# A change to a kernel

A Trainium2 kernel in raw Bass for eight cores. Each change is traced through the code before it is run; then its result is given, and at the end why.

## The inputs

From the reference program:

~~~python
D_MODEL = 1024
BATCH = 1
SEQ = 1024
DEPTH = 1
N_POOL_GROUPS = 4
POOL_WINDOWS = (2, 4, 8, 16)
D_POOL = D_MODEL // 2
POOL_GROUP_DIM = D_POOL // N_POOL_GROUPS
HEAD_DIM = 64
D_ATTN = D_MODEL - D_POOL
N_HEADS = D_ATTN // HEAD_DIM
D_MIX = D_POOL + D_ATTN
D_IN = D_POOL + 3 * D_ATTN
D_FF = ((8 * D_MODEL // 3 + 255) // 256) * 256
CONV_WIDTH = 3
Q_BLOCK = 128
N_MOD = 6
EPS = 1e-6
kernel_name = "hybrid_pool_stickbreaking_convffn_adaln"
_drawn_inputs = setup_inputs
def setup_inputs(seed: int = 0) -> dict:
    key = jax.random.key(seed)
    ks = jax.random.split(key, 20)
    f32 = jnp.float32
    n = lambda k, shape, s: jax.random.normal(k, shape, f32) * s
    return {
        "x": n(ks[0], (BATCH, SEQ, D_MODEL), 1.0),
        "c": n(ks[1], (BATCH, D_MODEL), 1.0),
        "ada_w": n(ks[2], (DEPTH, D_MODEL, N_MOD * D_MODEL), 0.5 * D_MODEL ** -0.5),
        "ada_b": n(ks[3], (DEPTH, N_MOD * D_MODEL), 0.02),
        "norm1_g": 1.0 + n(ks[4], (DEPTH, D_MODEL), 0.05),
        "w_in": n(ks[5], (DEPTH, D_MODEL, D_IN), D_MODEL ** -0.5),
        "pool_w": n(ks[6], (DEPTH, N_POOL_GROUPS, POOL_GROUP_DIM, POOL_GROUP_DIM), POOL_GROUP_DIM ** -0.5),
        "pool_b": n(ks[7], (DEPTH, N_POOL_GROUPS, POOL_GROUP_DIM), 0.02),
        "pool_scale": 1.0 + n(ks[8], (DEPTH, D_POOL), 0.1),
        "q_norm_g": 1.0 + n(ks[9], (DEPTH, HEAD_DIM), 0.05),
        "k_norm_g": 1.0 + n(ks[10], (DEPTH, HEAD_DIM), 0.05),
        "attn_out_g": 1.0 + n(ks[11], (DEPTH, N_HEADS, HEAD_DIM), 0.05),
        "w_out": n(ks[12], (DEPTH, D_MIX, D_MODEL), D_MIX ** -0.5),
        "norm2_g": 1.0 + n(ks[13], (DEPTH, D_MODEL), 0.05),
        "w_up": n(ks[14], (DEPTH, D_MODEL, 2 * D_FF), D_MODEL ** -0.5),
        "conv_w": n(ks[15], (DEPTH, CONV_WIDTH, 2 * D_FF), CONV_WIDTH ** -0.5),
        "conv_b": n(ks[16], (DEPTH, 2 * D_FF), 0.02),
        "w_down": n(ks[17], (DEPTH, D_FF, D_MODEL), D_FF ** -0.5),
    }
def setup_inputs(seed=0):
    import zlib
    import numpy as np
    out = dict(_drawn_inputs(seed))
    spreads = {}
    factors = {'norm1_g': 3.821,
     'pool_b': 8.0,
     'pool_scale': 3.098,
     'q_norm_g': 8.0,
     'k_norm_g': 8.0,
     'attn_out_g': 5.294,
     'norm2_g': 3.852,
     'conv_b': 8.0}
    for name, (base, spread) in spreads.items():
        noise = np.random.default_rng([zlib.crc32(name.encode()), seed]).standard_normal(out[name].shape)
        drawn = base * np.exp(spread * noise) if base else spread * noise
        out[name] = __import__('jax').numpy.asarray(drawn.astype(out[name].dtype))
    for name, factor in factors.items():
        out[name] = (out[name] * factor).astype(out[name].dtype)
    return out
~~~

## The kernel

This version passes the check below. Parts that the changes do not touch are left out, as marked.

~~~python
from contextlib import ExitStack
import numpy as np
import concourse.bass as bass
from concourse import mybir
F32 = mybir.dt.float32
F32R = mybir.dt.float32r
BF16 = mybir.dt.bfloat16
U32 = mybir.dt.uint32
ALU = mybir.AluOpType
ACT = mybir.ActivationFunctionType
AXIS = mybir.AxisListType
P = 128
CORES = 8
S = 1024
D = 1024
KT = D // P
DP = 512
GROUPS = 4
POOL_WINDOWS = (2, 4, 8, 16)
HEADS, HD = 8, 64
PAIRS = HEADS * HD // P
DFF = 2816
FT = DFF // P
NB = S // P
CONV_HALO = 2
HALO = 18
Q = P + CONV_HALO
OWN = P + HALO
QOFF = HALO - CONV_HALO
EPS = 1e-6
MASKED = -1e30
ABS_BITS = 0x7FFFFFFF
CH = 1024
HALF = 512
UNIT_HEADS = ((0, 3), (3, 6), (6, 8))
UNIT_COLS = tuple((a * Q, b * Q) for a, b in UNIT_HEADS)
NU = len(UNIT_HEADS)
SCALE1, SHIFT1, GATE1, SHIFT2, SCALE2, GATE2 = range(6)
ADA_ORDER = (1, 0, 2, 3, 4, 5)
QUARTERS, GATE2_STEPS = 4, 3
KEYS_FIRST, VALUES_FIRST = (1, 2, 3, 4, 0), 3
EARLY = len(KEYS_FIRST)
X_ORDER = (1, 2, 0, 3, 4, 5, 6, 7)
X_NTH = {b: n + 1 for n, b in enumerate(X_ORDER)}
K_NTH = {b: n + 1 for n, b in enumerate(KEYS_FIRST + (5, 6, 7))}
KBUFS = 5
XBUFS = 5
X_HOME = {**{b: (b, XBUFS + b) for b in range(EARLY)}, 5: (0, 1), 6: (2, 3), 7: (4, XBUFS + 4)}
FILL = [(kind, b, k) for kind, b in (("k", 5), ("v", 5), ("k", 6), ("v", 6), ("k", 7), ("v", 7)) for k in range(KT)]
FILL_TO = {1: (5, 10), 2: (15, 20), 3: (25, 30), 4: (34, 39), 5: (44, 48)}
POOL_IN = 1
DOWN_LAG = 2
SUMS_IN = ((16, 17), (18, 19, 20, 21), (22, 23, 24, 25), (26, 27, 28, 29), (30, 31, 32, 33), (34, 35, 36, 37), (38, 39), ())
OUT_FIRST = 3
KEY_ROWS_IN = ((2,), (3, 4), (5,), (6,), (), (7,), (), ())
VALUE_ROWS_IN = ((0, 1), (2, 3), (4,), (5,), (6,), (7,), (), ())
GATE2_IN = {6: 0, 9: 1, 12: 2, 15: 3}
FIRST = (("c", KT), ("ident", P))
PAR = (("expmask", NB), ("valid", 1), ("ada_b", 5 * KT), ("n1", KT), ("n2", KT), ("pool_b", GROUPS), ("pool_s", GROUPS),
       ("out_g", PAIRS), ("q_g", 1), ("k_g", 1), ("conv_w", 3 * 2 * FT), ("conv_b", 2 * FT))
TAB = (("headavg", P), ("keep", Q), ("invcnt", GROUPS * Q))
TAB2 = (("tri", P), ("mask0", Q), ("mask1", Q))
def columns_of(fields):
    cols, end = {}, 0
    for name, n in fields:
        cols[name] = slice(end, end + n)
        end += n
    return cols, end
FIRST_COL, FIRST_END = columns_of(FIRST)
PAR_COL, PAR_END = columns_of(PAR)
TAB_COL, TAB_END = columns_of(TAB)
# ... lines 72 to 81 left out
        s += [("ada", n) for n in SUMS_IN[b]]
    s += [("out", m) for m in range(OUT_FIRST)] + [("ada", n) for n in SUMS_IN[6]]
    s += [("out", m) for m in range(OUT_FIRST, KT)]
    for f in range(FT):
        s += [("gate", f), ("val", f), ("down", f)]
        if f % 2 and f < 2 * QUARTERS:
            s += [("gate2", f - 1), ("gate2", f)]
    return s
STREAM = weight_stream()
ROWS_IN = ("x", "xr")
RING0 = 5
RING1 = 16
def hybrid_layer(nc, w, cb, xb, xr, xo, first, par, tab, tab2, g2b, pw, out):
    with ExitStack() as ctx:
        base = (nc.sbuf_base + 31) // 32 * 32
        top = [base]
        def at(name, shape, dt, off):
            return nc.alloc_sbuf_tensor_at(name, shape, dt, offset=off)
        def take(nbytes):
            off = top[0]
            top[0] = (off + nbytes + 31) // 32 * 32
            assert top[0] <= 229368, top[0]
            return off
        def new(name, shape, dt=F32):
            n = 4 if dt != BF16 else 2
            for d in shape[1:]:
                n *= d
            return at(name, shape, dt, take(n))
        first_sb, par_sb, tab_sb = new("first", [P, FIRST_END]), new("params", [P, PAR_END]), new("tables", [P, TAB_END])
        ones = new("ones", [P, P])
        tri, negones = new("tri_r", [P, P], F32R), new("negones", [P, P], F32R)
        zeros_b, ident_b = new("zeros_b", [P, 512], BF16), new("ident_b", [P, P], BF16)
        mask_b = [new(f"mask_b{b}", [P, Q], BF16) for b in range(2)]
        c_act, c_row = new("c_act", [P, KT]), new("c_row", [P, D])
        mod_sum = new("mod_sum", [P, 5 * KT])
        modc = new("modc", [P, 5 * KT])
        gain = new("gain", [P, 2 * KT])
        qk_gain = new("qk_gain", [P, 1])
        x_own = new("x_own", [P, KT, OWN])
        ring = [new(f"ring{j}", [P, CH]) for j in range(RING0)]
        kv_at = take(4 * KT * HALF * 4)
        wk_hi, wk_lo, wv_hi, wv_lo = (at(name, [P, KT, HALF], F32R, kv_at + KT * HALF * 4 * j)
                                      for j, name in enumerate(("wk_hi", "wk_lo", "wv_hi", "wv_lo")))
        ring += [at(f"ring{RING0 + j}", [P, CH], F32, kv_at + 4 * CH * j) for j in range(RING1)]
        x_at = take(2 * XBUFS * KT * P * 4)
        x_buf = lambda name, j, shape, dt, off=0: at(name, shape, dt, x_at + 4 * KT * P * j + off)
        x_hi = [x_buf(f"x_hi{b}", X_HOME[b][0], [P, KT, P], F32R) for b in range(NB)]
        x_lo = [x_buf(f"x_lo{b}", X_HOME[b][1], [P, KT, P], F32R) for b in range(NB)]
        v_rows = [x_buf(f"v_rows{b}", XBUFS + b % 4, [P, HALF], F32, HALF * 4 * (b // 4)) for b in range(NB)]
        h_at = take(4 * KT * OWN)
        h_own, mix = at("h_own", [P, KT, OWN], F32, h_at), at("mix", [P, KT, Q], F32, h_at)
        sq = at("sq", [P, KT, OWN], F32, h_at)
        win_a = at("win_a", [P, GROUPS, OWN], F32, h_at)
        win_b = at("win_b", [P, GROUPS, OWN], F32, h_at + 4 * GROUPS * OWN)
        xss, rstd_x = new("xss", [P, NB]), new("rstd_x", [P, NB])
        shift_b = new("shift_b", [P, 2 * HALF])
        q_pad = new("q_pad", [P, HEADS, Q])
        k_at = take(KBUFS * HALF * 4)
        k_rows = [at(f"k_rows{j}", [P, HALF], F32, k_at + HALF * 4 * j) for j in range(KBUFS)]
        kn_at = take(2 * HALF * 4)
        kn = [at(f"kn{j}", [P, HALF], F32, kn_at + HALF * 4 * j) for j in range(2)]
        ksq = kn
        kT_at = take(2 * HALF * 4)
        kT = [at(f"kT{j}", [P, HALF], F32, kT_at + HALF * 4 * j) for j in range(2)]
        ksum, krstd = new("ksum", [P, HEADS]), new("krstd", [P, HEADS])
        shift_sum = [at("shift_sum_k", [P, HALF], F32, k_at), at("shift_sum_v", [P, HALF], F32, kT_at + HALF * 4)]
        rstd_own = at("rstd_own", [P, OWN], F32, kT_at + HALF * 4)
        tab2_sb = at("tables2", [P, TAB2_END], F32, kn_at + HALF * 4)
        u_cols = new("u_cols", [P, GROUPS, OWN])
        z_at = take(8 * HEADS * Q * 4)
        zbuf = lambda name, j, dt=F32: at(name, [P, HEADS * Q], dt, z_at + HEADS * Q * 4 * j)
        soft, loss, later, attn = zbuf("soft", 0), zbuf("loss", 1), zbuf("later", 2), zbuf("attn", 3)
        loss_hi, loss_lo = zbuf("loss_hi", 4, F32R), zbuf("loss_lo", 5, F32R)
        later_hi, later_lo = zbuf("later_hi", 6, F32R), zbuf("later_lo", 7, F32R)
        ring += [at(f"w_key{j}", [P, CH], F32, z_at + 4 * CH * j) for j in range(KT // 2)]
        ring += [at(f"w_query{j}", [P, CH], F32, z_at + 4 * CH * (KT // 2 + j)) for j in range(KT // 2)]
        qsq = at("qsq", [P, PAIRS * Q], F32, z_at)
        wpool, gate2_b = x_buf("wpool", 0, [P, GROUPS, P], F32), x_buf("gate2_b", 2, [P, D], F32)
        acc = [x_buf(f"gate2_acc{j}", 3, [P, 2, 256], F32, 2048 * j) for j in range(2)]
        osq = x_buf("osq", XBUFS + 4, [P, PAIRS * Q], F32)
        x2T, h2 = zbuf("x2T", 0), zbuf("h2", 1)
        sq2 = zbuf("sq2", 2)
        x2_rows = at("x2_rows", [P, D], F32, z_at + HEADS * Q * 4 * 3)
        out_rows = at("out_rows", [P, D], F32, z_at + HEADS * Q * 4 * 4)
        rstd2 = at("rstd2", [P, Q], F32, z_at + HEADS * Q * 4 * 5)
        wd_hi = [x_buf(f"wd_hi{n}", j, [P, D], F32R) for n, j in enumerate((0, 1, 4))]
        wd_lo = [x_buf(f"wd_lo{n}", XBUFS + j, [P, D], F32R) for n, j in enumerate((0, 1, 4))]
        ffn_at = z_at + HEADS * Q * 4 * 6
        ffn = lambda name, j, n=2, dt=F32: [at(f"{name}{i}", [P, P], dt, ffn_at + 4 * P * (j + i)) for i in range(n)]
        cgate, cval, silu, ff = ffn("cgate", 0), ffn("cval", 2), ffn("silu", 4), ffn("ff", 6)
        ff_hi, ff_lo = ffn("ff_hi", 8, 1 + DOWN_LAG, F32R), ffn("ff_lo", 9 + DOWN_LAG, 1 + DOWN_LAG, F32R)
        ps = ctx.enter_context(nc.psum_tensor("ps", [P, 8, 512], F32))
        KP, VP, KTB, Z0, O0 = 0, 1, 2, 3, 6
        def c_(name, a=0, b=None):
            t, sl = ((par_sb, PAR_COL[name]) if name in PAR_COL else (tab_sb, TAB_COL[name]) if name in TAB_COL else
                     (first_sb, FIRST_COL[name]))
            return t[:, sl.start + a:(sl.stop if b is None else sl.start + b)]
        def bc(ap, shape, axis):
            return ap.unsqueeze(axis).broadcast_to(shape)
        ident, headavg = c_("ident"), c_("headavg")
        def sem(name):
            return ctx.enter_context(nc.semaphore(name))
        s_cb, s_first = sem("c_rows_in"), sem("first_in")
        s_par, s_avg, s_tab, s_tab2 = sem("params_in"), sem("head_average_in"), sem("tables_in"), sem("copied_tables_in")
        s_xo, s_g2b, s_pw, s_out = (sem("x_own_in"), sem("gate2_bias_in"), sem("pool_weights_in"), sem("rows_stored"))
        s_ring = [sem(f"ring_in{j}") for j in range(len(ring))]
        s_fill, s_later0, s_setup = sem("fills_done"), sem("later_cleared"), sem("constants_ready")
        s_cact, s_crow = sem("c_act_ready"), sem("c_row_ready")
        s_adasum, s_g2sum = sem("modulation_summed"), sem("gate2_summed")
        s_gain, s_shift, s_mod, s_g2 = (sem("gain_ready"), sem("shift_ready"), sem("modulation_ready"),
                                        sem("gate2_piece_ready"))
        s_sq, s_ms, s_msread, s_rstd = (sem("own_squares_ready"), sem("own_mean_squares_ready"),
                                        sem("own_mean_squares_read"), sem("own_rstd_ready"))
        s_ownnorm, s_hown = sem("own_x_normed"), sem("h_own_ready")
        s_xhi, s_xlo = sem("x_hi_ready"), sem("x_split")
        s_xsq, s_rstdln, s_rstdx = sem("row_squares_summed"), sem("row_rstd_half"), sem("row_rstd_ready")
        s_wkhi, s_wklo, s_wvhi, s_wvlo = (sem("wk_hi_ready"), sem("wk_split"), sem("wv_hi_ready"), sem("wv_split"))
        s_shk, s_shv = sem("shift_products_k_summed"), sem("shift_products_v_summed")
        s_shps, s_shb = sem("shift_row_in_psum"), sem("shift_row_ready")
        s_qk, s_used = sem("q_products"), sem("u_weights_used")
        s_qsq, s_qms, s_qrstd, s_qpad, s_ucols = (sem("q_squared"), sem("q_mean_squares"), sem("q_rstd"), sem("q_ready"),
                                                  sem("u_ready"))
        s_k, s_v, s_kev, s_vev = sem("k_in_psum"), sem("v_in_psum"), sem("k_rows_ready"), sem("v_rows_ready")
        s_kraw, s_vraw = sem("k_raw_out_of_psum"), sem("v_raw_out_of_psum")
        s_ksq, s_ksum, s_krstd, s_kn = sem("k_squared"), sem("k_square_sums"), sem("k_rstd"), sem("k_normed")
        s_kturn, s_kT = sem("k_turned"), sem("kT_ready")
        s_z, s_abs, s_exp, s_ln, s_loss = (sem("scores_ready"), sem("abs_ready"), sem("exp_ready"), sem("softlog_ready"),
                                           sem("loss_ready"))
        s_losshi, s_losslo, s_laterhi, s_laterlo = (sem("loss_hi_ready"), sem("loss_lo_ready"), sem("later_hi_ready"),
                                                    sem("later_lo_ready"))
        s_later, s_e, s_attn, s_av = sem("later_ready"), sem("exponent_ready"), sem("attn_ready"), sem("attn_used")
        s_pool, s_pooled, s_y, s_mixp = (sem("pool_step"), sem("pooled_ready"), sem("pool_map_in_psum"),
                                         sem("pool_mix_ready"))
        s_osq, s_oms, s_orstd, s_mixo = sem("o_squared"), sem("o_mean_squares"), sem("o_rstd"), sem("o_mix_ready")
        s_proj, s_x2, s_sq2, s_ms2, s_rstd2, s_h2a, s_h2 = (
            sem("out_proj_in_psum"), sem("x2_ready"), sem("x2_squared"), sem("x2_mean_squares"), sem("x2_rstd"),
            sem("h2_scaled"), sem("h2_ready"))
        s_xturn, s_xrows = sem("x2_turned"), sem("x2_rows_ready")
        s_gate, s_val = sem("gate_in_psum"), sem("val_in_psum")
        s_cbase, s_ctap, s_conv = sem("conv_base_ready"), sem("conv_tap_added"), sem("conv_ready")
        s_silu, s_ff, s_ffhi, s_fflo = sem("silu_ready"), sem("ff_ready"), sem("ff_hi_ready"), sem("ff_lo_ready")
        s_wdhi, s_wdlo, s_down = sem("wd_hi_ready"), sem("wd_split"), sem("down_used")
        s_fin, s_rows = sem("ffn_gated"), [sem(f"out_quarter{j}_ready") for j in range(QUARTERS)]
        s_dchain = sem("vector_chain")
        slot_of, fill_of, prev_in = {}, {}, {}
        kv_end = STREAM.index(("out", OUT_FIRST))
        W_SLOT = RING0 + RING1
        fills, holder, n_ring = [0] * len(ring), {}, 0
        for n, chunk in enumerate(STREAM):
            if chunk[0] == "wk":
                j = W_SLOT + chunk[1]
            elif chunk[0] == "q":
                j = W_SLOT + KT // 2 + chunk[1]
            elif n < kv_end:
                j = n_ring % RING0
                n_ring += 1
            else:
                m = (n - kv_end) % (RING0 + RING1)
                j = RING0 + m if m < RING1 else (n_ring + m - RING1) % RING0
            slot_of[chunk], prev_in[chunk] = j, holder.get(j)
# ... lines 242 to 244 left out
        def arrived(chunk):
            return s_ring[slot_of[chunk]], fill_of[chunk]
# ... lines 247 to 256 left out
        def raw(chunk, k=None):
            t = ring[slot_of[chunk]]
            return t[:, :] if k is None else t[:, P * k:P * k + P]
        def half_of(kind, k):
            return raw((kind, k // 2))[:, HALF * (k % 2):HALF * (k % 2) + HALF]
        def flat(ap):
            return ap.rearrange("p a b -> p (a b)")
        def uc(g):
            return slice(*UNIT_COLS[g])
        def zps(g):
            a, b = UNIT_COLS[g]
            return ps[:, Z0 + g, 0:b - a]
        def k_ps(b):
            return ps[:, (Z0 + 2, VP, O0, O0 + 1, KP)[b] if b < EARLY else KP, :]
        def v_ps(b):
            return ps[:, (VP, O0, O0 + 1, KP)[b] if b < 4 else VP, :]
        def proj_ps(m):
            return ps[:, KP + m // 3, Q * (m % 3):Q * (m % 3) + Q]
        def y_ps(g):
            return ps[:, VP if g < 3 else KP, Q * (g % 3):Q * (g % 3) + Q]
        def quarter(j):
            return slice(256 * j, 256 * j + 256)
        def residual(engine, j):
            cols = quarter(j)
            return engine.tensor_tensor(out_rows[:, cols], out_rows[:, cols], x2_rows[:, cols], ALU.add)
        def x_cols(b):
            if b == 0:
                return x_own[:, :, HALO:], x_hi[0][:, :, :], x_lo[0][:, :, :]
            return raw(("x", b)), flat(x_hi[b][:, :, :]), flat(x_lo[b][:, :, :])
        def up_ps(f, half):
            return ps[:, Z0 + f % 3 if half == 0 else (KTB, O0, O0 + 1)[f % 3], 0:Q]
        gate2_tile = {j: f for f, j in GATE2_IN.items()}
        def gate2_ps(f):
            return ps[:, (KTB, O0, O0 + 1)[f % 3], 256:512]
# ... lines 291 to 331 left out
        def _(pool):
# ... lines 333 to 337 left out
            def chained(ins):
                ins.then_inc(s_pool, 1)
                steps[0] += 1
                pool.wait_ge(s_pool, steps[0])
            def pooling():
# ... lines 343 to 353 left out
                for win, g0 in ((a, 0), (b, 1)):
                    chained(g_.tensor_tensor(win[:, g0::2, QOFF:], win[:, g0::2, QOFF:], inv[:, g0::2, :], ALU.mult))
                    g_.tensor_tensor(u[:, g0::2, QOFF:], win[:, g0::2, QOFF:], u[:, g0::2, QOFF:],
                                     ALU.subtract).then_inc(s_pooled, 1)
            def gate2_sums(j):
                a, summed = acc[j % 2], GATE2_STEPS * j
# ... lines 360 to 379 left out
            for b in range(NB - 1):
                for g in range(NU):
                    pool.wait_ge(s_loss, NU * b + g + 1)
                    if b:
                        pool.wait_ge(s_laterlo, NU * (b - 1) + g + 1)
                    g_.tensor_tensor(later[:, uc(g)], later[:, uc(g)], loss[:, uc(g)], ALU.add).then_inc(s_later, 1)
                if b == POOL_IN:
                    pooling()
# ... lines 388 to 397 left out
        def _(act):
# ... lines 399 to 402 left out
            def wk_high(k):
                act.wait_ge(*arrived(("wk", k // 2)))
                act.wait_ge(s_gain, k + 1)
                a_.activation(wk_hi[:, k, :], half_of("wk", k), ACT.Identity, scale=gain[:, k:k + 1]).then_inc(s_wkhi, 1)
            def wv_high(k):
                act.wait_ge(*arrived(("wv", k // 2)))
                a_.activation(wv_hi[:, k, :], half_of("wv", k), ACT.Identity, scale=gain[:, k:k + 1]).then_inc(s_wvhi, 1)
            def x_high(b):
                if b == 0:
                    act.wait_ge(s_xo, 16)
                else:
                    act.wait_ge(*arrived(("x", b)))
                if b >= EARLY:
                    act.wait_ge(s_v, {5: 2, 6: 4, 7: 5}[b])
                src, hi, _ = x_cols(b)
                a_.activation(hi, src, ACT.Identity).then_inc(s_xhi, 1)
            def own_squares():
                a_.activation(sq[:, :, :], x_own[:, :, :], ACT.Square).then_inc(s_sq, 1)
            def own_rstd():
                act.wait_ge(s_ms, 1)
                a_.activation(rstd_own[:, :], ps[:, KTB, 0:OWN], ACT.Ln, bias=EPS, scale=1.0 / D).then_inc(s_msread, 1)
                act.wait_ge(s_msread, 1)
                a_.activation(rstd_own[:, :], rstd_own[:, :], ACT.Exp, scale=-0.5).then_inc(s_rstd, 1)
            def own_tile(k):
                act.wait_ge(s_ownnorm, 1)
                act.wait_ge(s_shift, k + 1)
                n = KT * SHIFT1 + k
                a_.activation(h_own[:, k, :], h_own[:, k, :], ACT.Identity, scale=gain[:, k:k + 1],
                              bias=modc[:, n:n + 1]).then_inc(s_hown, 1)
            def row_rstd(b):
                act.wait_ge(*arrived(("xr", b)))
                a_.activation(raw(("xr", b)), raw(("xr", b)), ACT.Square, accum_out=xss[:, b:b + 1]).then_inc(s_xsq, 1)
                act.wait_ge(s_xsq, b + 1)
                a_.activation(rstd_x[:, b:b + 1], xss[:, b:b + 1], ACT.Ln, bias=EPS, scale=1.0 / D).then_inc(s_rstdln, 1)
                act.wait_ge(s_rstdln, b + 1)
                a_.activation(rstd_x[:, b:b + 1], rstd_x[:, b:b + 1], ACT.Exp, scale=-0.5).then_inc(s_rstdx, 1)
            def shift_row(half):
                act.wait_ge(s_shps, half + 1)
                a_.activation(shift_b[:, HALF * half:HALF * half + HALF], ps[:, KTB, :], ACT.Identity).then_inc(s_shb, 1)
            def query_squares():
                act.wait_ge(s_qk, KT)
                for bank, n, lo in ((Z0, 3 * Q, 0), (Z0 + 1, Q, 3 * Q)):
                    a_.activation(qsq[:, lo:lo + n], ps[:, bank, 0:n], ACT.Square).then_inc(s_qsq, 1)
            def query_rstd():
                for j, (bank, n, lo) in enumerate(((Z0 + 2, 3 * Q, 0), (KTB, Q, 3 * Q))):
                    act.wait_ge(s_qms, j + 1)
                    a_.activation(qsq[:, lo:lo + n], ps[:, bank, 0:n], ACT.Ln, bias=EPS).then_inc(s_qrstd, 1)
                act.wait_ge(s_qrstd, 2)
                a_.activation(qsq[:, :], qsq[:, :], ACT.Exp, scale=-0.5).then_inc(s_qrstd, 1)
            def pooled_input(j, bank, a, b):
                act.wait_ge(s_used, (3, 4)[j])
                a_.activation(u_cols[:, a:b, :], ps[:, bank, 0:(b - a) * OWN].rearrange("p (g t) -> p g t", t=OWN),
                              ACT.Identity).then_inc(s_ucols, 1)
            def key_raw(b):
                act.wait_ge(s_k, K_NTH[b])
                a_.activation(k_rows[b][:, :], k_ps(b), ACT.Identity).then_inc(s_kraw, 1)
            def value_raw(b):
                act.wait_ge(s_v, b + 1)
                a_.activation(v_rows[b][:, :], v_ps(b), ACT.Identity).then_inc(s_vraw, 1)
            def key_squares(b):
                act.wait_ge(s_kev, b + 1)
                if b == 1:
                    act.wait_ge(s_setup, 6)
                if b >= 2:
                    act.wait_ge(s_kturn, b - 1)
                a_.activation(ksq[b % 2][:, :], k_rows[b % KBUFS][:, :], ACT.Square).then_inc(s_ksq, 1)
            def key_rstd(b):
                act.wait_ge(s_ksum, b + 1)
                if b:
                    act.wait_ge(s_kn, b)
                a_.activation(krstd[:, :], ksum[:, :], ACT.Ln, bias=EPS, scale=1.0 / HD).then_inc(s_krstd, 1)
                act.wait_ge(s_krstd, 2 * b + 1)
                a_.activation(krstd[:, :], krstd[:, :], ACT.Exp, scale=-0.5).then_inc(s_krstd, 1)
            def key_cols(b):
                act.wait_ge(s_kturn, b + 1)
                if b >= 2:
                    act.wait_ge(s_z, NU * (b - 1))
                a_.activation(kT[b % 2][:, :], ps[:, KTB, :], ACT.Identity).then_inc(s_kT, 1)
            def softlog(b):
                for g in range(NU + 1):
                    if g < NU:
                        act.wait_ge(s_abs, NU * b + g + 1)
                        a_.activation(soft[:, uc(g)], soft[:, uc(g)], ACT.Exp, scale=-1.0).then_inc(s_exp, 1)
                    if g:
                        act.wait_ge(s_exp, NU * b + g)
                        a_.activation(soft[:, uc(g - 1)], soft[:, uc(g - 1)], ACT.Ln, bias=1.0).then_inc(s_ln, 1)
            def loss_high(b):
                for g in range(NU):
                    act.wait_ge(s_loss, NU * b + g + 1)
                    if b:
                        act.wait_ge(s_e, NU * (b - 1) + g + 1)
                    a_.activation(loss_hi[:, uc(g)], loss[:, uc(g)], ACT.Identity).then_inc(s_losshi, 1)
            def weights(b):
                for g in range(NU):
                    act.wait_ge(s_e, NU * b + g + 1)
                    if b:
                        act.wait_ge(s_av, b)
                    a_.activation(attn[:, uc(g)], zps(g), ACT.Exp, bias=c_("expmask", b, b + 1)).then_inc(s_attn, 1)
            def later_high(b):
                for g in range(NU):
                    act.wait_ge(s_later, NU * b + g + 1)
                    act.wait_ge(s_e, NU * b + g + 1)
                    a_.activation(later_hi[:, uc(g)], later[:, uc(g)], ACT.Identity).then_inc(s_laterhi, 1)
            x_high(1)
            act.wait_ge(s_first, 16)
            a_.activation(c_act[:, :], c_("c"), ACT.Silu).then_inc(s_cact, 1)
            act.preload_act_table_set("natural_log_exp_and_others")
            wk_high(0)
            x_high(2)
            x_high(0)
            wk_high(1)
            x_high(3)
            wk_high(2)
            own_squares()
            x_high(4)
            for k in range(3, 6):
                wk_high(k)
            own_rstd()
            for k in range(6, KT):
                wk_high(k)
            wv_high(0)
            for b in KEYS_FIRST[:4]:
                key_raw(b)
            wv_high(1)
            own_tile(0)
            own_tile(1)
            for k in range(2, KT):
                wv_high(k)
                if k % 2:
                    own_tile(k - 1)
                    own_tile(k)
            row_rstd(0)
            query_squares()
            shift_row(0)
            value_raw(0)
            key_squares(0)
            row_rstd(1)
            key_rstd(0)
            query_rstd()
            key_cols(0)
            value_raw(1)
            value_raw(2)
            key_squares(1)
            key_rstd(1)
            for b in range(NB):
                softlog(b)
                loss_high(b)
                if b == 0:
                    shift_row(1)
                    value_raw(3)
                if b + 1 < NB:
                    key_cols(b + 1)
                if b < 3:
                    x_high(b + 5)
                weights(b)
                if b + 1 < NB:
                    later_high(b)
                if b == 0:
                    value_raw(4)
                    pooled_input(0, O0, 0, 3)
                    pooled_input(1, O0 + 1, 3, 4)
                if b < 3:
                    row_rstd(2 + 2 * b)
                    row_rstd(3 + 2 * b)
                if b + 2 < NB:
                    key_squares(b + 2)
                    key_rstd(b + 2)
            act.wait_ge(s_av, NB)
            for j in range(2):
                a_.activation(osq[:, 2 * Q * j:2 * Q * j + 2 * Q], ps[:, O0 + j, 0:2 * Q], ACT.Square).then_inc(s_osq, 1)
            for j in range(2):
                act.wait_ge(s_oms, j + 1)
                sl = osq[:, 2 * Q * j:2 * Q * j + 2 * Q]
                a_.activation(sl, ps[:, Z0 + j, 0:2 * Q], ACT.Ln, bias=EPS).then_inc(s_orstd, 1)
                act.wait_ge(s_orstd, 2 * j + 1)
                a_.activation(sl, sl, ACT.Exp, scale=-0.5).then_inc(s_orstd, 1)
            for m in range(KT):
# ... lines 580 to 586 left out
            for j in range(2):
                act.wait_ge(s_xturn, j + 1)
                a_.activation(x2_rows[:, 512 * j:512 * j + 512], ps[:, O0 + j, :], ACT.Identity).then_inc(s_xrows, 1)
            def conv_base(f, half, src, dst, ready):
                j = FT * half + f
                act.wait_ge(ready, f + 1)
                if f >= 2:
                    act.wait_ge(s_ff, f - 1)
                a_.activation(dst[f % 2][:, :], src[:, CONV_HALO:], ACT.Identity,
                              scale=c_("conv_w", 2 * 2 * FT + j, 2 * 2 * FT + j + 1),
                              bias=c_("conv_b", j, j + 1)).then_inc(s_cbase, 1)
            def ff_high(f):
                act.wait_ge(s_ff, f + 1)
                if f > DOWN_LAG:
                    act.wait_ge(s_down, f - DOWN_LAG)
                a_.activation(ff_hi[f % (DOWN_LAG + 1)][:, :], ff[f % 2][:, :], ACT.Identity).then_inc(s_ffhi, 1)
            for f in range(FT):
                conv_base(f, 0, up_ps(f, 0), cgate, s_gate)
# ... lines 605 to 607 left out
                if f > DOWN_LAG:
                    act.wait_ge(s_down, f - DOWN_LAG)
                a_.activation(wd_hi[f % (DOWN_LAG + 1)][:, :], raw(("down", f)), ACT.Identity).then_inc(s_wdhi, 1)
                act.wait_ge(s_conv, 2 * f + 1)
                a_.activation(silu[f % 2][:, :], cgate[f % 2][:, :], ACT.Silu).then_inc(s_silu, 1)
# ... lines 613 to 615 left out
        def _(dve):
            v_ = nc.vector
            links = [0]
            def chained(ins):
                ins.then_inc(s_dchain, 1)
                links[0] += 1
                dve.wait_ge(s_dchain, links[0])
            def add_bias(which):
                a = KT * which
                return v_.tensor_tensor(modc[:, a:a + KT], mod_sum[:, a:a + KT], c_("ada_b", a, a + KT), ALU.add)
            def ada_sum(n):
                dve.wait_ge(*arrived(("ada", n)))
                src = raw(("ada", n))
                v_.scalar_tensor_tensor(out=src, in0=src, scalar=1.0, in1=c_row[:, :], op0=ALU.mult, op1=ALU.mult,
                                        accum_out=mod_sum[:, n:n + 1]).then_inc(s_adasum, 1)
            def gain_of(k):
                dve.wait_ge(s_adasum, k + 1)
                v_.tensor_scalar(gain[:, k:k + 1], mod_sum[:, k:k + 1], modc[:, k:k + 1], c_("n1", k, k + 1), ALU.add,
                                 ALU.mult).then_inc(s_gain, 1)
            def shift_of(k):
                n = KT * SHIFT1 + k
                dve.wait_ge(s_adasum, n + 1)
                v_.tensor_scalar(modc[:, n:n + 1], mod_sum[:, n:n + 1], c_("ada_b", n, n + 1), None,
                                 ALU.add).then_inc(s_shift, 1)
            def wk_low(k):
                dve.wait_ge(s_wkhi, k + 1)
                v_.scalar_tensor_tensor(out=wk_lo[:, k, :], in0=half_of("wk", k), scalar=gain[:, k:k + 1],
                                        in1=wk_hi[:, k, :].bitcast(F32), op0=ALU.mult,
                                        op1=ALU.subtract).then_inc(s_wklo, 1)
            def wv_low(k):
                dve.wait_ge(s_wvhi, k + 1)
                v_.scalar_tensor_tensor(out=wv_lo[:, k, :], in0=half_of("wv", k), scalar=gain[:, k:k + 1],
                                        in1=wv_hi[:, k, :].bitcast(F32), op0=ALU.mult,
                                        op1=ALU.subtract).then_inc(s_wvlo, 1)
            def x_low(b):
                dve.wait_ge(s_xhi, X_NTH[b])
                src, hi, lo = x_cols(b)
                v_.tensor_tensor(lo, src, hi.bitcast(F32), ALU.subtract).then_inc(s_xlo, 1)
            def shift_product(kind, k):
                n = KT * SHIFT1 + k
# ... lines 656 to 664 left out
            def normed_rows(dst, src, b, cols):
                return v_.scalar_tensor_tensor(out=dst, in0=src, scalar=rstd_x[:, b:b + 1], in1=shift_b[:, cols],
                                               op0=ALU.mult, op1=ALU.add)
# ... lines 668 to 680 left out
            def value_rows(b):
                dve.wait_ge(s_rstdx, b + 1)
                dve.wait_ge(s_shb, 2)
                if b < 5:
                    dve.wait_ge(s_vraw, b + 1)
                    src = v_rows[b][:, :]
                else:
                    dve.wait_ge(s_v, b + 1)
                    src = v_ps(b)
                normed_rows(v_rows[b][:, :], src, b, slice(HALF, 2 * HALF)).then_inc(s_vev, 1)
            def key_sums(b):
                dve.wait_ge(s_ksq, b + 1)
                if b:
                    dve.wait_ge(s_krstd, 2 * b)
                v_.tensor_reduce(ksum[:, :], ksq[b % 2][:, :].rearrange("p (h d) -> p h d", d=HD), AXIS.X,
                                 ALU.add).then_inc(s_ksum, 1)
            def key_norm(b):
                dve.wait_ge(s_krstd, 2 * b + 2)
                v_.tensor_tensor(kn[b % 2][:, :].rearrange("p (h d) -> p h d", d=HD),
                                 k_rows[b % KBUFS][:, :].rearrange("p (h d) -> p h d", d=HD),
                                 bc(krstd[:, :], [P, HEADS, HD], 2), ALU.mult).then_inc(s_kn, 1)
            def magnitudes(b):
                for g in range(NU):
                    dve.wait_ge(s_z, NU * b + g + 1)
                    if b:
                        dve.wait_ge(s_loss, NU * (b - 1) + g + 1)
                    v_.tensor_scalar(soft[:, uc(g)].bitcast(U32), zps(g).bitcast(U32), ABS_BITS, None,
                                     ALU.bitwise_and).then_inc(s_abs, 1)
            def losses(b):
                for g in range(NU):
                    dve.wait_ge(s_ln, NU * b + g + 1)
                    if b:
                        dve.wait_ge(s_later, NU * (b - 1) + g + 1)
                    v_.scalar_tensor_tensor(out=loss[:, uc(g)], in0=zps(g), scalar=0.0, in1=soft[:, uc(g)],
                                            op0=ALU.max, op1=ALU.add).then_inc(s_loss, 1)
            def loss_low(b):
                for g in range(NU):
                    dve.wait_ge(s_losshi, NU * b + g + 1)
                    v_.tensor_tensor(loss_lo[:, uc(g)], loss[:, uc(g)], loss_hi[:, uc(g)].bitcast(F32),
                                     ALU.subtract).then_inc(s_losslo, 1)
            def later_low(b):
                for g in range(NU):
                    dve.wait_ge(s_laterhi, NU * b + g + 1)
                    v_.tensor_tensor(later_lo[:, uc(g)], later[:, uc(g)], later_hi[:, uc(g)].bitcast(F32),
                                     ALU.subtract).then_inc(s_laterlo, 1)
            def pool_maps():
                dve.wait_ge(s_y, 1)
                for g in range(GROUPS):
                    v_.tensor_scalar(mix[:, g, :], y_ps(g), c_("pool_b", g, g + 1), c_("pool_s", g, g + 1), ALU.add,
                                     ALU.mult).then_inc(s_mixp, 1)
            def gate2_quarter(j, f):
                cols = quarter(j)
                if j == 0:
                    dve.wait_ge(s_g2b, 16)
                v_.tensor_tensor(gate2_b[:, cols], gate2_ps(f), gate2_b[:, cols], ALU.add).then_inc(s_g2, 1)
            def padded_queries():
                dve.wait_ge(s_qrstd, 3)
                dve.wait_ge(s_setup, 1)
                dve.wait_ge(s_fill, 3)
                for bank, n, m in ((Z0, 3, 0), (Z0 + 1, 1, 3)):
                    for par in range(2):
                        rows = slice(HD * par, HD * par + HD)
                        v_.scalar_tensor_tensor(out=q_pad[rows, 2 * m + par:2 * (m + n):2, :],
                                                in0=ps[rows, bank, 0:n * Q].rearrange("p (m t) -> p m t", t=Q),
                                                scalar=qk_gain[rows, :],
                                                in1=qsq[rows, Q * m:Q * (m + n)].rearrange("p (m t) -> p m t", t=Q),
                                                op0=ALU.mult, op1=ALU.mult).then_inc(s_qpad, 1)
            def scale_step(k):
                ada_sum(k)
                gain_of(k)
                wk_low(k)
# ... lines 752 to 769 left out
            dve.wait_ge(s_fill, 2)
            v_.tensor_scalar(negones[:, :], ones[:, :], -1.0, None, ALU.mult).then_inc(s_setup, 1)
            dve.wait_ge(s_first, 16)
            v_.tensor_copy(ident_b[:, :], ident).then_inc(s_setup, 1)
            for j in range(KT // 2):
                for k in (2 * j, 2 * j + 1):
                    wv_low(k)
                for k in (2 * j, 2 * j + 1):
                    ada_sum(KT + k)
                    shift_of(k)
                    shift_product("wk", k)
                for k in (2 * j, 2 * j + 1):
                    shift_product("wv", k)
                if j == 2:
                    dve.wait_ge(s_tab2, 16)
                    for b in range(2):
                        v_.tensor_copy(mask_b[b][:, :], tab2_sb[:, TAB2_COL[f"mask{b}"]]).then_inc(s_setup, 1)
                    v_.tensor_copy(tri[:, :], tab2_sb[:, TAB2_COL["tri"]]).then_inc(s_setup, 1)
            key_rows(0)
            key_sums(0)
            key_rows(1)
            key_norm(0)
            padded_queries()
            key_sums(1)
            key_norm(1)
            for b in range(NB):
                magnitudes(b)
                if b == 6:
                    pool_maps()
                losses(b)
                loss_low(b)
                sums = SUMS_IN[b]
                if b != 3:
                    for n in KEY_ROWS_IN[b]:
                        key_rows(n)
                if b < 5:
                    value_rows(VALUE_ROWS_IN[b][0])
                if b < 3:
                    x_low(b + 5)
                for n in sums[:1]:
                    ada_sum(n)
                if b + 1 < NB:
                    later_low(b)
                if b < 2:
                    value_rows(VALUE_ROWS_IN[b][1])
                if b + 2 < NB:
                    key_sums(b + 2)
                for n in sums[1:-1]:
                    ada_sum(n)
                if b == 3:
                    key_rows(6)
                if b + 2 < NB:
                    key_norm(b + 2)
                for n in sums[1:][-1:]:
                    ada_sum(n)
                if b == 5:
                    value_rows(7)
            dve.wait_ge(s_adasum, 5 * KT)
            dve.wait_ge(s_osq, 1)
            for which in (GATE1, SHIFT2):
                add_bias(which).then_inc(s_mod, 1)
# ... lines 831 to 844 left out
            def shifted(k):
                sl = slice(Q * k, Q * k + Q)
                dve.wait_ge(s_h2a, k + 1)
                col = KT * SHIFT2 + k
                v_.scalar_tensor_tensor(out=h2[:, sl], in0=h2[:, sl], scalar=modc[:, col:col + 1], in1=c_("keep"),
                                        op0=ALU.add, op1=ALU.mult).then_inc(s_h2, 1)
# ... lines 851 to 872 left out
            def ff_low(f):
                dve.wait_ge(s_ffhi, f + 1)
                j = f % (DOWN_LAG + 1)
                if f > DOWN_LAG:
                    dve.wait_ge(s_down, f - DOWN_LAG)
                v_.tensor_tensor(ff_lo[j][:, :], ff[f % 2][:, :], ff_hi[j][:, :].bitcast(F32),
                                 ALU.subtract).then_inc(s_fflo, 1)
            for f in range(FT):
                taps(f, 0, cgate)
# ... lines 882 to 885 left out
                v_.tensor_tensor(wd_lo[j][:, :], raw(("down", f)), wd_hi[j][:, :].bitcast(F32),
                                 ALU.subtract).then_inc(s_wdlo, 1)
                taps(f, 1, cval)
                dve.wait_ge(s_silu, f + 1)
# ... lines 890 to 896 left out
            def gated(j):
                h, lo = divmod(256 * j, 512)
                dve.wait_ge(s_down, FT + h)
                v_.tensor_tensor(out_rows[:, quarter(j)], ps[:, KP + h, lo:lo + 256], gate2_b[:, quarter(j)],
                                 ALU.mult).then_inc(s_fin, 1)
# ... lines 902 to 910 left out
        def _(pe):
            t_ = nc.tensor
            def zero(bank, n):
                return t_.matmul(ps[:, bank, 0:n], zeros_b[:, 0:P], zeros_b[:, 0:n], start=True, stop=True)
            def add(dst, lhsT, rhs):
                return t_.matmul(dst, lhsT, rhs, start=False, stop=True, skip_group_check=True)
            def own_mean_squares():
                pe.wait_ge(s_fill, 2)
                pe.wait_ge(s_sq, 1)
                for k in range(KT):
                    mm = t_.matmul(ps[:, KTB, 0:OWN], ones[:, :], sq[:, k, :], start=(k == 0), stop=(k == KT - 1))
                mm.then_inc(s_ms, 1)
            def gate2_rows(j, f):
                pe.wait_ge(s_g2sum, GATE2_STEPS * (j + 1))
                return t_.matmul(gate2_ps(f), ones[:, :], acc[j % 2][:, 0, :], start=True, stop=True, skip_group_check=True)
            def column_tile(dst, chunk, moving):
                pe.wait_ge(*arrived(chunk))
                for k in range(KT):
                    mm = t_.matmul(dst, raw(chunk, k), moving(k), start=(k == 0), stop=(k == KT - 1))
                return mm
            def pooled_input(g):
                dst = ps[:, O0 + g // 3, OWN * (g % 3):OWN * (g % 3) + OWN]
                column_tile(dst, ("u", g), lambda k: h_own[:, k, :]).then_inc(s_used, 1)
            def products(b, k, dst, w_hi, w_lo):
                hi, lo = x_hi[b][:, k, :], x_lo[b][:, k, :]
                t_.matmul(dst, hi, w_hi[:, k, :], start=(k == 0), stop=False)
                t_.matmul(dst, hi, w_lo[:, k, :], start=False, stop=False)
                return t_.matmul(dst, lo, w_hi[:, k, :], start=False, stop=(k == KT - 1))
# ... lines 939 to 947 left out
            def values(b, k):
                pe.wait_ge(s_wvlo, k + 1)
                if k == 0:
                    pe.wait_ge(s_xlo, X_NTH[b])
                    pe.wait_ge(*((s_kraw, b + 1) if b < 4 else (s_vraw, 1) if b == 4 else (s_vraw, 5) if b == 5 else (s_vev, b)))
                mm = products(b, k, v_ps(b), wv_hi, wv_lo)
                if k == KT - 1:
                    mm.then_inc(s_v, 1)
            def fill(steps):
                for kind, b, k in steps:
                    (keys if kind == "k" else values)(b, k)
            def queries(k):
                pe.wait_ge(s_hown, k + 1)
                pe.wait_ge(*arrived(("q", k // 2)))
                for m in range(PAIRS):
                    mm = add(ps[:, Z0 + m // 3, Q * (m % 3):Q * (m % 3) + Q], half_of("q", k)[:, P * m:P * m + P],
                             h_own[:, k, QOFF:])
                mm.then_inc(s_qk, 1)
            def shift_row(half):
                pe.wait_ge(*((s_shk, s_shv)[half], KT))
                pe.wait_ge(*((s_msread, s_kT)[half], 1))
                t_.matmul(ps[:, KTB, :], ones[:, :], shift_sum[half][:, :], start=True, stop=True).then_inc(s_shps, 1)
            def query_means():
                pe.wait_ge(s_avg, 16)
                for j, (dst, n, lo) in enumerate(((Z0 + 2, 3 * Q, 0), (KTB, Q, 3 * Q))):
                    pe.wait_ge(s_qsq, j + 1)
                    pe.wait_ge(*((s_kev, 1) if j == 0 else (s_shb, 1)))
                    t_.matmul(ps[:, dst, 0:n], headavg, qsq[:, lo:lo + n], start=True, stop=True).then_inc(s_qms, 1)
            def turn_keys(b):
                pe.wait_ge(s_kn, b + 1)
                if b == 0:
                    pe.wait_ge(s_qrstd, 2)
                    pe.wait_ge(s_first, 16)
                elif b == 1:
                    pe.wait_ge(s_shb, 2)
                else:
                    pe.wait_ge(s_kT, b)
                for p in range(PAIRS):
                    mm = t_.transpose(ps[:, KTB, P * p:P * p + P], kn[b % 2][:, P * p:P * p + P], ident)
                mm.then_inc(s_kturn, 1)
            def scores(b):
                pe.wait_ge(s_kT, b + 1)
                for g, (h0, h1) in enumerate(UNIT_HEADS):
                    if b:
                        pe.wait_ge(s_attn, NU * (b - 1) + g + 1)
                    for h in range(h0, h1):
                        z = ps[:, Z0 + g, Q * (h - h0):Q * (h - h0) + Q]
                        keys_of = kT[b % 2][:, P * (h // 2):P * (h // 2) + P]
                        mm = t_.matmul(z, keys_of, q_pad[:, h, :], start=(h == h0), stop=True, skip_group_check=True)
                        if b < 2:
                            mm = add(z, ident_b[:, :], mask_b[b][:, :])
                    mm.then_inc(s_z, 1)
            def exponents(b):
                for g in range(NU):
                    pe.wait_ge(s_losshi, NU * b + g + 1)
                    add(zps(g), tri[:, :], loss_hi[:, uc(g)])
                    if b:
                        pe.wait_ge(s_laterlo, NU * (b - 1) + g + 1)
                        add(zps(g), negones[:, :], later_hi[:, uc(g)])
                        add(zps(g), negones[:, :], later_lo[:, uc(g)])
                for g in range(NU):
                    pe.wait_ge(s_losslo, NU * b + g + 1)
                    add(zps(g), tri[:, :], loss_lo[:, uc(g)]).then_inc(s_e, 1)
            def outputs(b):
                pe.wait_ge(s_vev, b + 1)
                pe.wait_ge(s_attn, NU * b + NU)
                for h in range(HEADS):
                    p, rows = h // 2, slice(HD * (h % 2), HD * (h % 2) + HD)
                    mm = add(ps[rows, O0 + p // 2, Q * (p % 2):Q * (p % 2) + Q], v_rows[b][:, HD * h:HD * h + HD],
                             attn[:, Q * h:Q * h + Q])
                mm.then_inc(s_av, 1)
            def project(m, es):
                if 0 in es:
                    pe.wait_ge(*arrived(("out", m)))
                for e in es:
                    mm = add(proj_ps(m), raw(("out", m), e), mix[:, e, :])
                return mm
            pe.wait_ge(s_fill, 1)
            zero(Z0, 3 * Q)
            zero(Z0 + 1, Q)
            for k in range(2):
                for b in (1, 2, 0):
                    keys(b, k)
            for k in range(2):
                keys(3, k)
            for b in (1, 2, 0, 3):
                keys(b, 2)
            for k in range(3):
                keys(4, k)
            own_mean_squares()
            for k in range(3, KT):
                for b in KEYS_FIRST:
                    keys(b, k)
# ... lines 1041 to 1161 left out
def tiles(a, k):
    return np.ascontiguousarray(a.reshape(k, P, -1).transpose(1, 0, 2))
def lay_out(i):
# ... lines 1165 to 1186 left out
    fill = {
        "tri": np.where(r >= r.T, -1.0, 0.0), "headavg": (r // HD == r.T // HD) / float(HD),
        "mask0": np.where(r + CONV_HALO >= t, MASKED, 0.0), "mask1": np.where(r >= P - CONV_HALO + t, MASKED, 0.0),
        "ada_b": np.concatenate([col(ada_b[v]) for v in ADA_ORDER[:5]], 1),
        "n1": col(i["norm1_g"]), "n2": col(i["norm2_g"]), "pool_b": col(i["pool_b"]), "pool_s": col(i["pool_scale"]),
        "out_g": col(i["attn_out_g"]), "q_g": np.tile(np.asarray(i["q_norm_g"])[0], 2)[:, None],
        "k_g": np.tile(np.asarray(i["k_norm_g"])[0], 2)[:, None], "conv_w": col(i["conv_w"]), "conv_b": col(i["conv_b"]),
# ... lines 1194 to 1216 left out
def build_program(nc):
    n_w = sum(c[0] not in ROWS_IN for c in STREAM)
    shapes = {"w": (n_w, P, CH), "cb": (P, D), "xb": (NB - 1, P, CH), "xr": (NB, P, D), "xo": (P, KT, OWN),
              "first": (P, FIRST_END), "par": (P, PAR_END), "tab": (P, TAB_END), "tab2": (P, TAB2_END), "g2b": (P, D), "pw": (P, GROUPS, P)}
    aps = [nc.dram_tensor(name, shape, F32, kind="ExternalInput").ap() for name, shape in shapes.items()]
    out = nc.dram_tensor("rows", (P, D), F32, kind="ExternalOutput").ap()
    hybrid_layer(nc, *aps, out)
# ... lines 1224 to 1238 left out
~~~

## The check

Each version is built for the chip and then run in the instruction-level simulator with its race detector on. The run must end, and the outputs must be finite and agree with the reference within bounds. A version can fail by a data race, a semaphore race, a deadlock, NaN or inf, wrong values, a read of memory that it has not written, or a refusal by the build. The simulator fills memory that was never written with NaN and refuses most reads of bytes that still belong to an earlier tile. The race detector takes semaphore waits and drains, with what follows from them, as order. Queue order serves between TensorE's matmuls and transposes, except in the row-tile case below; on another engine it does not order a compute instruction's write after an earlier compute instruction's read, whatever the distance. It also counts as data races, when nothing orders them, two engines on one PSUM bank and 32-partition quadrant, reads included; two matmuls from different row tiles of one tiling mode into one bank and quadrant; and two Pool instructions in which different Q7 cores both read or both write the same 16 partitions, the cores being counted from each operand's start partition. A wait on an engine's compute instruction covers its earlier compute instructions. Most reads of SBUF or PSUM bytes last written under another tensor's name are refused, padding included.

## Change 1, to the kernel above

~~~diff
--- before.py
+++ after.py
@@ -109,7 +109,7 @@
             return at(name, shape, dt, take(n))
         first_sb, par_sb, tab_sb = new("first", [P, FIRST_END]), new("params", [P, PAR_END]), new("tables", [P, TAB_END])
         ones = new("ones", [P, P])
-        tri, negones = new("tri_r", [P, P], F32R), new("negones", [P, P], F32R)
+        tri, negones = new("tri", [P, P]), new("negones", [P, P], F32R)
         zeros_b, ident_b = new("zeros_b", [P, 512], BF16), new("ident_b", [P, P], BF16)
         mask_b = [new(f"mask_b{b}", [P, Q], BF16) for b in range(2)]
         c_act, c_row = new("c_act", [P, KT]), new("c_row", [P, D])
@@ -151,7 +151,6 @@
         z_at = take(8 * HEADS * Q * 4)
         zbuf = lambda name, j, dt=F32: at(name, [P, HEADS * Q], dt, z_at + HEADS * Q * 4 * j)
         soft, loss, later, attn = zbuf("soft", 0), zbuf("loss", 1), zbuf("later", 2), zbuf("attn", 3)
-        loss_hi, loss_lo = zbuf("loss_hi", 4, F32R), zbuf("loss_lo", 5, F32R)
         later_hi, later_lo = zbuf("later_hi", 6, F32R), zbuf("later_lo", 7, F32R)
         ring += [at(f"w_key{j}", [P, CH], F32, z_at + 4 * CH * j) for j in range(KT // 2)]
         ring += [at(f"w_query{j}", [P, CH], F32, z_at + 4 * CH * (KT // 2 + j)) for j in range(KT // 2)]
@@ -207,8 +206,7 @@
         s_kturn, s_kT = sem("k_turned"), sem("kT_ready")
         s_z, s_abs, s_exp, s_ln, s_loss = (sem("scores_ready"), sem("abs_ready"), sem("exp_ready"), sem("softlog_ready"),
                                            sem("loss_ready"))
-        s_losshi, s_losslo, s_laterhi, s_laterlo = (sem("loss_hi_ready"), sem("loss_lo_ready"), sem("later_hi_ready"),
-                                                    sem("later_lo_ready"))
+        s_laterhi, s_laterlo = sem("later_hi_ready"), sem("later_lo_ready")
         s_later, s_e, s_attn, s_av = sem("later_ready"), sem("exponent_ready"), sem("attn_ready"), sem("attn_used")
         s_pool, s_pooled, s_y, s_mixp = (sem("pool_step"), sem("pooled_ready"), sem("pool_map_in_psum"),
                                          sem("pool_mix_ready"))
@@ -486,12 +484,6 @@
                     if g:
                         act.wait_ge(s_exp, NU * b + g)
                         a_.activation(soft[:, uc(g - 1)], soft[:, uc(g - 1)], ACT.Ln, bias=1.0).then_inc(s_ln, 1)
-            def loss_high(b):
-                for g in range(NU):
-                    act.wait_ge(s_loss, NU * b + g + 1)
-                    if b:
-                        act.wait_ge(s_e, NU * (b - 1) + g + 1)
-                    a_.activation(loss_hi[:, uc(g)], loss[:, uc(g)], ACT.Identity).then_inc(s_losshi, 1)
             def weights(b):
                 for g in range(NU):
                     act.wait_ge(s_e, NU * b + g + 1)
@@ -546,7 +538,6 @@
             key_rstd(1)
             for b in range(NB):
                 softlog(b)
-                loss_high(b)
                 if b == 0:
                     shift_row(1)
                     value_raw(3)
@@ -711,13 +702,9 @@
                     dve.wait_ge(s_ln, NU * b + g + 1)
                     if b:
                         dve.wait_ge(s_later, NU * (b - 1) + g + 1)
+                        dve.wait_ge(s_e, NU * (b - 1) + g + 1)
                     v_.scalar_tensor_tensor(out=loss[:, uc(g)], in0=zps(g), scalar=0.0, in1=soft[:, uc(g)],
                                             op0=ALU.max, op1=ALU.add).then_inc(s_loss, 1)
-            def loss_low(b):
-                for g in range(NU):
-                    dve.wait_ge(s_losshi, NU * b + g + 1)
-                    v_.tensor_tensor(loss_lo[:, uc(g)], loss[:, uc(g)], loss_hi[:, uc(g)].bitcast(F32),
-                                     ALU.subtract).then_inc(s_losslo, 1)
             def later_low(b):
                 for g in range(NU):
                     dve.wait_ge(s_laterhi, NU * b + g + 1)
@@ -797,7 +784,6 @@
                 if b == 6:
                     pool_maps()
                 losses(b)
-                loss_low(b)
                 sums = SUMS_IN[b]
                 if b != 3:
                     for n in KEY_ROWS_IN[b]:
@@ -999,15 +985,13 @@
                     mm.then_inc(s_z, 1)
             def exponents(b):
                 for g in range(NU):
-                    pe.wait_ge(s_losshi, NU * b + g + 1)
-                    add(zps(g), tri[:, :], loss_hi[:, uc(g)])
+                    pe.wait_ge(s_loss, NU * b + g + 1)
+                    mm = add(zps(g), tri[:, :], loss[:, uc(g)])
                     if b:
                         pe.wait_ge(s_laterlo, NU * (b - 1) + g + 1)
                         add(zps(g), negones[:, :], later_hi[:, uc(g)])
-                        add(zps(g), negones[:, :], later_lo[:, uc(g)])
-                for g in range(NU):
-                    pe.wait_ge(s_losslo, NU * b + g + 1)
-                    add(zps(g), tri[:, :], loss_lo[:, uc(g)]).then_inc(s_e, 1)
+                        mm = add(zps(g), negones[:, :], later_lo[:, uc(g)])
+                    mm.then_inc(s_e, 1)
             def outputs(b):
                 pe.wait_ge(s_vev, b + 1)
                 pe.wait_ge(s_attn, NU * b + NU)
~~~

### Trace

1. Hunks in order:
 - `tri` goes from F32R under the name "tri_r" to F32 under the name "tri", same `[P, P]` and same bytes. `negones` keeps F32R.
 - The names `loss_hi` and `loss_lo` disappear (z slots 4 and 5). The `take` for z is unchanged.
 - `s_losshi` and `s_losslo` are removed. `s_laterhi` and `s_laterlo` stay.
 - ACT `loss_high` and its call are removed.
 - DVE `losses` gains a wait on `s_e`. DVE `loss_low` and its call are removed.
 - PE `exponents` waits on `s_loss`, multiplies F32 `tri` by F32 `loss`, and increments `s_e` inside the single loop over g. It touches banks Z0..Z0+2 (3, 4, 5).

2. Names and space. An F32 element and an F32R element are both 4 bytes under `new`, so every later address is unchanged. Among printed SBUF names none other is "tri"; the table field "tri" is only a key in `TAB2_COL`. The writer is `v_.tensor_copy(tri[:, :], tab2_sb[:, TAB2_COL["tri"]])`, which writes all 128 columns under the new name and still gives its `s_setup` increment. PE's wait for that setup value lies in omitted lines and is not altered by a hunk. No printed line outside the removed ones uses the four removed names.

3. Is the new matmul legal? Both operands are F32 in SBUF with K = 128. The moving widths are 3Q = 390, 390 and 2Q = 260, each no more than 512, into one bank each. F32 pairs are already multiplied by `ones` with `sq`, and `add` already serves F32 in `queries`. `negones` with `later_hi` or `later_lo` stays F32R with F32R, so no instruction mixes the two types. Accumulation in PSUM is fp32, so F32, F32R and bf16 contributions to one bank add alike.

4. The value. Before, z received tri·loss_hi + tri·loss_lo, which sums to tri·loss. Now it receives tri·loss in full fp32. In trip b = 0 the `scores` matmul for h = h0 has `start=True`, which clears the bits of that bank over the quadrants written (the Trainium skill's PSUM page). Later heads find clear bits on their own columns and overwrite, then set them. `exponents` writes with `start=False` on columns 0:390 or 0:260, all set, so it adds. The later terms still appear for b = 1..7, both halves. Nothing in the sum is dropped.

5. Could PE overwrite z while DVE still reads it for `losses`? The read of `zps(g)` ends with `.then_inc(s_loss, 1)`. PE waits `s_loss >= 3b + g + 1`. For b = 0, g = 0 that is 1; for b = 3, g = 1 it is 11; for b = 7, g = 2 it is 24. `losses` makes 3 increments per trip, 24 in all. `magnitudes(b)` reads the same banks earlier on DVE, covered by the same wait. The suspicion ends at the `s_loss` wait.

6. Bank conflicts from the earlier `s_e`. In the new order PE may write bank 4 while ACT reads bank 3 in `weights`, and DVE may be in `losses` for bank 5. Bank 3's last PE write in the trip is `mm` for g = 0: the loss matmul when b = 0, otherwise the `later_lo` matmul. `mm.then_inc(s_e, 1)` sits on exactly that instruction. ACT waits `s_e >= 3b + g + 1` before reading `zps(g)`. The old second visit to each bank is gone, so nothing writes bank 3 after its `s_e` until `scores(b + 1)`, which waits `s_attn >= 3b + g + 1`. The engines meet on different banks only.

7. The buffer `loss` now has a new reader, PE. Its next writer is `losses(b)`, b >= 1, at the same g. Readers of the old contents:
 - Pool's `later + loss`, closed by `s_later >= 3(b-1) + g + 1`; Pool's loop makes 21 increments, and b = 7, g = 2 asks for 21.
 - PE's matmul, closed by the added `s_e >= 3(b-1) + g + 1`. At b = 1, g = 0 that is 1; at b = 4, g = 1 it is 11; at b = 7, g = 2 it is 21. Increment number 3(b-1)+g+1 is on the loss matmul or on a later PE matmul of the same g. Matmuls complete in program order (the Trainium skill's TensorE page), so it covers the loss read.
 - ACT and DVE high/low reads no longer exist.
 After b = 7 these bytes become `h2`. That stage comes behind ACT's `act.wait_ge(s_av, NB)` and PE's later projection matmuls, and `outputs(7)` follows `exponents(7)` since it needs `s_attn` 24, which needs `s_e` 24.

8. Does the new wait close a circle? `magnitudes(b)` on DVE already waits `s_z`, which PE gives only after `s_attn` of b-1, which ACT gives only after `s_e` of b-1. By `losses(b)` the added condition already holds. PE `exponents(b)` needs `s_loss` from DVE and `s_laterlo` of b-1; `later_low(b-1)` is issued in DVE's previous trip. No circle forms.

9. Waits that vanished, and what they carried transitively.
 - PE lost `s_losshi`, ACT's progress up to `loss_high(b)`. `s_loss` follows `dve.wait_ge(s_ln, ...)`, and for g the Ln of g directly precedes on ACT; `value_raw(1)`, `value_raw(2)` and `query_rstd` lie before `softlog(0)`. Only the removed instructions fall between.
 - DVE lost `s_losshi`; it retains `s_ln` 3b + 3 from `losses`, the same ACT point.
 - ACT lost its wait on `s_loss`. Between `softlog(b)` and `weights(b)` it issues `shift_row(1)`, `value_raw(3)`, `key_cols(b+1)` and `x_high(b+5)`. Each has its own wait (`s_shps`, `s_v`, `s_kturn`, `s_v` 2/4/5). For b = 0, `x_high(5)` writes home 0, last read by DVE in `x_low(0)` and by PE; `s_v >= 2` comes after PE waited `s_xlo`, so both are covered. `weights` regains DVE progress through `s_e`.

10. Later halves. ACT writes `later_hi` for b after `s_e >= 3b + g + 1`, and PE's reads of the previous `later_hi` and `later_lo` both precede that increment, since `mm` is reassigned to the `later_lo` matmul. DVE writes `later_lo` after `s_laterhi`, hence after the same point. At b = 0 there is no earlier PE read.

11. Bytes of z slots 4 and 5. They span 16640..24960 and formerly went from w_query contents to loss_hi/loss_lo, then `out_rows` and `rstd2`. Now the w_query bytes stay until `out_rows` and `rstd2` are written. PE's reads of w_query end with `queries`, before `scores(0)`. `gated` writes every quarter of `out_rows` before `residual` reads it. The omitted `rstd2` stage is not touched. No stale-name read arises in printed code.

12. Weighing. No race, lost term, missing writer or circular wait was found. The riskiest new access is PE's read of `loss` against the rewrite in `losses(b)`, closed by `dve.wait_ge(s_e, NU * (b - 1) + g + 1)`. The remaining doubt is whether an omitted line uses a removed name. The forecast is a pass.

Verdict before the run: it passes the check (chance of passing: 93 in 100).

### Result

The version passed the check. It also gave the right result on a Trainium2 chip.

## Why change 1 passed

A near version failed with a data race:

~~~text
PsumBankConflict: PSUM bank conflict (core 0): PE WRITE(ps) and the earlier DVE READ(ps) both use PSUM bank 3, partitions 0-31, and nothing orders them: the earlier instruction is DVE instruction #105 and engine PE is only synchronized with DVE instructions through #103.
Prior Instruction I-1701 : DVE TensorScalarPtr wait:S[loss_ready]>=1 out=[dt.uint32@soft_140_set:[[1040, 128], [1, 390]]] in=[dt.uint32@ps_set+1536:[[4096, 128], [1, 390]], 2147483647] op0=AluOpType.bitwise_and reverse0=False op1=AluOpType.bypass reverse1=False apply_transpose=False is_tensor_scalar_addr=False is_scalar_tensor_tensor=False is_tensor_tensor_scan=False negate_second_output=False  update:S[abs_ready]++1
[cut]
~~~

From that version to this one:

~~~diff
--- before.py
+++ after.py
@@ -986,10 +986,11 @@
             def exponents(b):
                 for g in range(NU):
+                    pe.wait_ge(s_loss, NU * b + g + 1)
+                    mm = add(zps(g), tri[:, :], loss[:, uc(g)])
                     if b:
                         pe.wait_ge(s_laterlo, NU * (b - 1) + g + 1)
                         add(zps(g), negones[:, :], later_hi[:, uc(g)])
-                        add(zps(g), negones[:, :], later_lo[:, uc(g)])
-                    pe.wait_ge(s_loss, NU * b + g + 1)
-                    add(zps(g), tri[:, :], loss[:, uc(g)]).then_inc(s_e, 1)
+                        mm = add(zps(g), negones[:, :], later_lo[:, uc(g)])
+                    mm.then_inc(s_e, 1)
             def outputs(b):
                 pe.wait_ge(s_vev, b + 1)
~~~

The easiest place to break was PE's first write into a score bank in `exponents(b)` for b >= 1, while DVE still has to read that bank in `magnitudes(b)` and `losses(b)`. Here `pe.wait_ge(s_loss, NU * b + g + 1)` comes before every `add(zps(g), ...)`. The increment it waits for sits on the last DVE read of that bank in the trip, so it covers the earlier read in `magnitudes` too.

The near version waited only on `s_laterlo`, value `NU * (b - 1) + g + 1`, before adding the two `later` products. `later_low(b - 1)` stands before `magnitudes(b)` on DVE, so that wait says nothing about the new reads. The message shows this. The DVE `bitwise_and` with `wait:S[loss_ready]>=1` is `magnitudes(1)` at g = 0, and offset 1536 is bank 3 (3 × 512). PE knew DVE only through #103, and the read is #105. The PE write is likely the `negones` product with `later_hi`.

The original kernel put `pe.wait_ge(s_losshi, NU * b + g + 1)` first, and that count follows `s_loss`. The check's rule decides: two engines on one bank and quadrant need an order, reads included. The Trainium skill's PSUM page calls such an overlap a hardware error. The near version on a chip: not run.

The trace in hindsight. The forecast was right. Step 5 decided it: `s_loss` precedes PE's writes and covers both `losses` and `magnitudes`. Step 7's s_e counts of 1, 11 and 21 recount correctly.

Step 9 is false in "Only the removed instructions fall between": after the Ln of g = 0, `softlog` still issues the Exp of g = 2 and the Ln of g = 1 and g = 2 before `loss_high`. These touch `soft` only.

Step 2 leaned on left-out lines for PE's setup wait, as did step 11 for `rstd2`, and step 12 left open an unseen use of a removed name. The pass settles these for the simulator, and the chip run gave the right result.

To carry over. When a matmul group's adds into a PSUM bank are reordered, check that the wait ahead of the first add, not just the last, covers every earlier read of that bank by other engines in the same trip. A wait on an operand's readiness from the previous trip does not do so.
